# A change to a kernel

A Trainium2 kernel in raw Bass. Each change is traced through the code before it is run; then its result is given, and at the end why.

## The inputs

From the reference program:

~~~python
D_MODEL = 1024
BATCH = 1
SEQ = 128
DEPTH = 1
DEC_BATCH = 1
DEC_SEQ = 256
PAST_LEN = 128
GRID_W = 64
POOL_WIDTH = 512
POOL_GROUPS = 4
POOL_GROUP_DIM = POOL_WIDTH // POOL_GROUPS
POOL_WINDOWS = (2, 4, 8, 16)
MLSTM_HEADS = 4
MLSTM_HEAD_DIM = 128
MLSTM_WIDTH = MLSTM_HEADS * MLSTM_HEAD_DIM
MIX_WIDTH = POOL_WIDTH + MLSTM_WIDTH
N_DIR = 2
GATE_COLS = N_DIR * 2 * MLSTM_HEADS
IN_COLS = POOL_WIDTH + 4 * MLSTM_WIDTH + GATE_COLS
CHUNK = 64
N_EXPERTS = 64
TOP_K = 6
N_EXPERT_GROUPS = 8
TOPK_GROUPS = 4
EXPERT_DIM = 256
SHARED_DIM = 256
ROUTED_SCALE = 2.5
N_MOD = 6
EPS = 1e-6
kernel_name = "hybrid_pool_mlstm_moe_flow_step"
_drawn_inputs = setup_inputs
def setup_inputs(seed: int = 0) -> dict:
    key = jax.random.key(seed)
    ks = jax.random.split(key, 26)
    D = D_MODEL
    H, Dh = MLSTM_HEADS, MLSTM_HEAD_DIM
    def nrm(k, shape, s):
        return jax.random.normal(k, shape, jnp.float32) * s
    def gain(k):
        return 1.0 + nrm(k, (DEPTH, D), 0.05)
    b_i = nrm(ks[0], (DEPTH, N_DIR, 1, H), 0.1)
    b_f = 3.0 + 3.0 * jax.random.uniform(ks[1], (DEPTH, N_DIR, 1, H), jnp.float32)
    return {
        "x_prompt": nrm(ks[2], (BATCH, SEQ, D), 1.0),
        "x_sample": nrm(ks[3], (DEC_BATCH, DEC_SEQ, D), 1.0),
        "state_C": nrm(ks[4], (DEC_BATCH, DEPTH, N_DIR, H, Dh, Dh), 0.3),
        "state_n": nrm(ks[5], (DEC_BATCH, DEPTH, N_DIR, H, Dh), 0.3),
        "state_m": nrm(ks[6], (DEC_BATCH, DEPTH, N_DIR, H), 1.0),
        "c": nrm(ks[7], (DEC_BATCH, D), 1.0),
        "c_ctx": nrm(ks[8], (D,), 1.0),
        "w_ada": nrm(ks[9], (DEPTH, D, N_MOD * D), 0.5 * D ** -0.5),
        "b_ada": nrm(ks[10], (DEPTH, N_MOD * D), 0.1),
        "g_pre_mix": gain(ks[11]),
        "w_in": nrm(ks[12], (DEPTH, D, IN_COLS), D ** -0.5),
        "b_gate": jnp.concatenate([b_i, b_f], axis=2),
        "w_pool": nrm(ks[13], (DEPTH, POOL_GROUPS, POOL_GROUP_DIM, POOL_GROUP_DIM), POOL_GROUP_DIM ** -0.5),
        "pool_scale": 1.0 + nrm(ks[14], (DEPTH, POOL_WIDTH), 0.1),
        "w_out": nrm(ks[15], (DEPTH, MIX_WIDTH, D), MIX_WIDTH ** -0.5),
        "g_post_mix": gain(ks[16]),
        "g_pre_ffn": gain(ks[17]),
        "w_router": nrm(ks[18], (DEPTH, D, N_EXPERTS), D ** -0.5),
        "b_router": nrm(ks[19], (DEPTH, N_EXPERTS), 0.01),
        "w_expert_gu": nrm(ks[20], (DEPTH, N_EXPERTS, D, 2 * EXPERT_DIM), D ** -0.5),
        "w_expert_down": nrm(ks[21], (DEPTH, N_EXPERTS, EXPERT_DIM, D), EXPERT_DIM ** -0.5),
        "w_shared_gu": nrm(ks[22], (DEPTH, D, 2 * SHARED_DIM), D ** -0.5),
        "w_shared_down": nrm(ks[23], (DEPTH, SHARED_DIM, D), SHARED_DIM ** -0.5),
        "g_post_ffn": gain(ks[24]),
    }
def setup_inputs(seed=0):
    import zlib
    import numpy as np
    out = dict(_drawn_inputs(seed))
    spreads = {}
    factors = {'g_post_ffn': 4.048}
    for name, (base, spread) in spreads.items():
        noise = np.random.default_rng([zlib.crc32(name.encode()), seed]).standard_normal(out[name].shape)
        drawn = base * np.exp(spread * noise) if base else spread * noise
        out[name] = __import__('jax').numpy.asarray(drawn.astype(out[name].dtype))
    for name, factor in factors.items():
        out[name] = (out[name] * factor).astype(out[name].dtype)
    return out
~~~

## The kernel

This version passes the check below. Parts that the changes do not touch are left out, as marked.

~~~python
from contextlib import ExitStack
import numpy as np
import concourse.bass as bass
from concourse import mybir
P = 128
D = 1024
NC = D // P
T_CTX, T_LAT = 128, 256
T = T_CTX + T_LAT
NT = T // P
GRID_W = 64
WINDOWS = (2, 4, 8, 16)
H = 4
DH = 128
DV = DH + 1
MW = H * DH
# ... lines 17 to 32 left out
FIXED = 5
TRIPLES = 3
# ... lines 35 to 47 left out
def plan():
    three = list(range(FIXED, FIXED + TRIPLES))
# ... lines 50 to 68 left out
    for g in groups:
        first, made = 0, []
# ... lines 71 to 77 left out
PLAN = plan()
# ... lines 79 to 119 left out
AX = mybir.AxisListType
C_IDENT = 0
# ... lines 122 to 160 left out
    def add(self, instruction):
        instruction.then_inc(self.semaphore, 1)
        self.count = self.count + 1
    def wait(self):
        self.engine.wait_ge(self.semaphore, self.count)
    def link(self, instruction):
        self.add(instruction)
        self.wait()
def build_layer(nc, t_in, t_out):
    with ExitStack() as ctx:
        cursor = [(nc.sbuf_base + 31) // 32 * 32]
        def at(name, shape, offset, dt=F32):
            return nc.alloc_sbuf_tensor_at(name, shape, dt, offset=offset)
# ... lines 174 to 183 left out
        def sem(name):
            return ctx.enter_context(nc.semaphore(name))
# ... lines 186 to 202 left out
        tT_lo = at("tT_lo", [P, NC, T], cursor[0], F32R)
        hT_at = cursor[0]
        hT = place("hT", [P, NC, T])
        w_hi = [at(f"w_hi{k}", [P, NC // 2, MW], tail[k], F32R) for k in range(2)]
        tT_hi = [at(f"tT_hi{k}", [P, NC // 2, T], tail[2 + k], F32R) for k in range(2)]
# ... lines 208 to 217 left out
        part = at("part", [P, NE], cursor[0] + 2560)
# ... lines 219 to 231 left out
        BC = region(24576)
        Z = region(49152)
        w_gu.append(at("w_gu4", [P, NC, 2 * F], Z + 24576))
        w_dn.append(at("w_dn4", [P, 2, D], Z + 40960))
        assert cursor[0] <= nc.sbuf_usable_end, (cursor[0], nc.sbuf_usable_end)
        ident = const[:, C_IDENT:C_IDENT + P]
# ... lines 238 to 246 left out
        g_t = at("g_t", [36, T], BC + 3072)
# ... lines 248 to 251 left out
        ident_r = at("ident_r", [36, 36], BC + 23552, F32R)
        mx_hi = at("mx_hi", [36, T], BC + 3072, F32R)
# ... lines 254 to 262 stand in the diff
        w_pool = at("w_pool", [P, len(WINDOWS), P], BC + 21248)
        g_nat = at("g_nat", [36, 3, T], BC + 15104)
# ... lines 265 to 272 left out
        onehot_over = at("onehot_over", [P, NT, P], Z + 40960, F32R)
        last_sq = at("last_sq", [P, D], BC)
        last_t = [at("last_t0", [P, D], BC + 4096), at("last_t1", [P, D], Z + 24576), at("last_t2", [P, D], Z + 36864)]
        u_tok = at("u_tok", [P, NT, MW], Z)
        hsum = at("hsum", [P, NT, MW], Z)
        o_tok = at("o_tok", [P, NT, MW], Z + 6144)
        qT = at("qT", [P, H, T], Z + 12288)
        kT = at("kT", [P, H, T], Z + 18432)
        v1 = at("v1", [P, NT, H, DV], Z + 24576)
        k_tok = at("k_tok", [P, MW], Z + 30784)
        poolm = at("poolm", [P, len(WINDOWS), T_CTX + 2 * T_LAT], Z + 32832)
        c0n = at("c0n", [P, 2 * H, DV], Z + 43072)
        gT = at("gT", [P, 3, NT, 2 * H], Z + 47200)
        emT = at("emT", [P, NT, 2 * H], Z + 47488)
        modT = at("modT", [P, 2, NC, 2], Z + 47584)
# ... lines 288 to 294 stand in the diff
        h_lo = at("h_lo", [P, NT, NC, P], Z + 12288, F32R)
        gate_rows = [at("gate_ctx", [P, D], Z + 28672), at("gate_lat", [P, D], Z + 32768)]
        junk = at("junk", [P, D], Z + 36864)
        tn = at("tn", [P, D], Z + 24576)
        hp = at("hp", [P, D], Z + 28672)
# ... lines 300 to 329 left out
        def bank(b, a=0, z=512):
            return psum[:, 512 * b + a:512 * b + z]
        x_in, ct_in, const_in = sem("x_in"), sem("ct_in"), sem("const_in")
        rows_in, gate_in, pool_in = sem("rows_in"), sem("gate_in"), sem("pool_in")
# ... lines 334 to 341 left out
        dve_own, act_own = sem("dve_own"), sem("act_own")
        q_in, sel_ready, ada_part, ada_summed = sem("q_in"), sem("sel_ready"), sem("ada_part"), sem("ada_summed")
# ... lines 344 to 351 stand in the diff
            sem("gT_done"), sem("gT_ready"), sem("em_ready"), sem("ktok_done"), sem("ktok_ready"))
        w_lo_last = sem("w_lo_last")
# ... lines 354 to 391 left out
        def rows_to_dram(engine, m, first, end, semaphore):
            engine.dma_start(mod_dram[m, first:end, :].rearrange("i (j x) -> j i x", j=4), modrow[m:m + 97:32, first:end, :])\
                .then_inc(semaphore, 16)
        def row_from_dram(engine, dst, m, first, semaphore):
            engine.dma_start(dst, mod_dram[m:m + 1, first:first + 2, :].rearrange("m i x -> m (i x)").broadcast_to([P, D]))\
                .then_inc(semaphore, 16)
        w_ada = t_in["w_ada"][0].rearrange("(p c) n -> p c n", c=NC)
        w_in = t_in["w_in"][0].rearrange("(c p) n -> p c n", p=P)
# ... lines 400 to 404 left out
        COL = {"u": 0, "q": MW, "k": 2 * MW, "v": 3 * MW, "o": 4 * MW}
        order = ["a0", "a2", "q", "a1", "a3", "a4", "a5", "k", "v", "a6", "a7", "o", "u", "a8", "a9",
                 "w0", "w1", "a10", "a11", "s"]
        chunk = {name: i for i, name in enumerate(order)}
        PRE = len(order) // PSLOTS
        assert len(order) % PSLOTS == 0 and chunk["s"] % PSLOTS == PSLOTS - 1
# ... lines 411 to 432 left out
        def wait_chunk(engine, name):
            engine.wait_ge(gu_used[chunk[name] % PSLOTS], chunk[name] // PSLOTS + 1)
        def wait_unit(engine, n):
            if n in ends:
                wait_chunk(engine, ends[n])
            else:
                engine.wait_ge(z_done, n + 1 - sum(m < n for m in ends))
# ... lines 440 to 447 left out
        ON_ACT = (3, 7)
# ... lines 449 to 464 left out
        def last_low(engine, first, end, semaphore):
            s = chunk["w1"] % PSLOTS
            engine.wait_ge(w_hi_ready, LAST_HALF + 1)
            engine.tensor_tensor(w_lo[s][:, first:end, :], w_gu[s][:, first:end, :],
                                 w_hi[1][:, first - 4:end - 4, :].bitcast(F32), ALU.subtract).then_inc(semaphore, 1)
        def three(t, out, lhs, rhs, start, stop):
            t.matmul(out, lhs[0], rhs[0], start=start, stop=False)
            t.matmul(out, lhs[0], rhs[1], start=False, stop=False)
            return t.matmul(out, lhs[1], rhs[0], start=False, stop=stop)
# ... lines 474 to 478 left out
        def natural(d, tile):
            if d == 0:
                return slice(P * tile, P * tile + P)
            first = T_CTX - 1 if tile == 0 else T - 1 - P * (tile - 1)
            last = first - P
# ... lines 484 to 509 left out
        HALF = (slice(0, NC // 2), slice(NC // 2, NC))
# ... lines 511 to 515 left out
        def gu_half(s, h):
            return gu_first[s] if h is HALF[0] else gu_in[s]
# ... lines 518 to 535 left out
        def columns_of(b, c):
            first = unit[b][c, 0]
            steps = [unit[b][c, g] - first for g in (1, 2)]
            assert all(unit[b][c, g] == first + sum(d for n, d in enumerate(steps) if g >> n & 1)
# ... lines 540 to 542 left out
            at_bit = [slice(None) if 1 << (4 - n) in steps else first >> (4 - n) & 1 for n in range(5)]
# ... lines 544 to 549 left out
        def _(sp):
# ... lines 551 to 553 left out
            def constants_of_mixer():
# ... lines 555 to 557 left out
                with nc.allow_non_contiguous_dma(reason="a few hundred single values"):
                    sp.dma_start(pool_scale, t_in["pool_scale"][0].rearrange("(g e) -> e g", e=P)).then_inc(pool_in, 16)
                    sp.dma_start(c0n[:, :, DH:DV].rearrange("p r o -> p (r o)"),
# ... lines 561 to 567 stand in the diff
                if i >= PSLOTS:
                    sp.wait_ge(gu_used[s], i // PSLOTS)
                if name == "q" and "q" in issued[turn + 1:]:
# ... lines 571 to 576 left out
                if name == "a6":
# ... lines 578 to 681 left out
            for n in range(2):
                cols = slice(512 * n, 512 * (n + 1))
# ... lines 684 to 688 left out
        def _(a):
            own = Chain(a, act_own)
            a.wait_ge(zeroed, 1)
# ... lines 692 to 694 left out
            a.dma_start(const[:, :], t_in["shape_constants"]).then_inc(const_in, 16)
            own.link(a.activation(sum_sq2[:, 0:1], eps, ACT.Sqrt))
            a.wait_ge(x_in, 16 * NT)
            for i in range(NT):
                own.link(a.activation(hT[:, 0:4, 0:D // 4], x[:, i, :].rearrange("p (a b) -> p a b", a=4), ACT.Square,
                                      accum_out=sum_sq[:, i:i + 1]))
            a.activation(sum_sq, sum_sq, ACT.Sqrt, bias=eps, scale=1.0 / D).then_inc(sq_ready, 1)
            a.wait_ge(ct_in, 32)
            a.activation(scT[:, :, 0:2], ct.rearrange("p m c -> p c m"), ACT.Silu).then_inc(sc_ready, 1)
            def high(k):
                w, half = SPLIT[k]
                i = chunk[w]
                if k == 0:
                    a.wait_ge(q_in, 16)
                else:
                    a.wait_ge(gu_in[i % PSLOTS], 16 * (i // PSLOTS + 1))
                half_free(a, k)
                a.activation(w_hi[half][:, :, :], w_gu[i % PSLOTS][:, 4 * half:4 * half + 4, :], ACT.Copy)\
                    .then_inc(w_hi_ready, 1)
            high(0)
            def shifted(c):
                for m, (lo, hi) in enumerate(((0, T_CTX), (T_CTX, T))):
                    a.activation(hT[:, c, lo:hi], psum[:, T * c + lo:T * c + hi], ACT.Identity,
                                 bias=modT[:, 0, c, m:m + 1], scale=modT[:, 1, c, m:m + 1]).then_inc(h1_act, 1)
            def high_tokens(first, end):
                here = [c for c in range(end) if c in ON_ACT]
                a.wait_ge(h1_dve, 2 * (end - len(here)))
                if here:
                    a.wait_ge(h1_act, 2 * len(here))
                a.activation(tT_hi[first // 4][:, first % 4:end - 4 * (first // 4), :], hT[:, first:end, :], ACT.Copy)\
                    .then_inc(th_ready, 1)
            a.wait_ge(modT_ready, 1)
# ... lines 727 to 729 left out
            high(1)
            a.wait_ge(modT_ready, 2)
# ... lines 732 to 737 stand in the diff
                if w == "q":
                    a.activation(qT[:, i, :], bank(z_bank(n), 0, T), ACT.Copy).then_inc(z_act, 1)
                elif w == "k":
                    a.activation(kT[:, i, :], bank(z_bank(n), 0, T), ACT.Copy, scale=DH ** -0.5).then_inc(z_act, 1)
                elif w == "u":
                    a.activation(u_tok[:, i, :], bank(z_bank(n)), ACT.Copy).then_inc(z_act, 1)
# ... lines 744 to 759 stand in the diff
            for d in range(2):
                a.dma_start(t_out[4][0, 0, d].rearrange("(h o) -> h o", o=1),
                            g_b[32 * d:32 * d + H, T_CTX - 1:T_CTX]).then_inc(m_out, 16)
            a.wait_ge(mod_a_ready, 2)
# ... lines 764 to 769 stand in the diff
            a.activation(emT[:, :, :], gT[:, 1, :, :], ACT.Exp, scale=-1.0).then_inc(em_ready, 1)
            for rows, dst, src in MAXIMA:
                a.activation(mx_hi[rows, dst], g_lf[rows, src], ACT.Copy).then_inc(mxhi_ready, 1)
            high(8)
            for n in range(11, 14):
                z_evac(n)
            own.link(a.activation(sum_sq2[:, 0:1], eps, ACT.Exp))
            high(9)
# ... lines 778 to 784 stand in the diff
            def high_pool():
                a.wait_ge(yp_ready, 3)
                a.activation(tT_hi[0][:, :, :], hT[:, 0:4, :], ACT.Copy).then_inc(th_ready, 1)
            def numerators(n):
# ... lines 789 to 793 left out
                for i in range(1, NT):
                    a.activation(nd[n % 2][:, i, :], bank(7, DV * (i - 1), DV * i), ACT.Copy,
                                 scale=gT[:, 2, i, row:row + 1]).then_inc(nd_ready, 1)
                a.activation(c0n[:, row, :], bank(7, 2 * DV, 3 * DV), ACT.Copy).then_inc(c_ready, 1)
            def exponentials(n):
# ... lines 799 to 802 left out
                a.activation(kw[n % 2][:, :], k_tok[:, DH * h:DH * (h + 1)], ACT.Copy,
                             scale=gT[:, 2, 0, row:row + 1]).then_inc(kw_ready, 1)
                a.wait_ge(masked, n + 1)
                if n >= 2:
                    a.wait_ge(p_ready, n - 1)
                for b, (ks, qs) in enumerate(blocks(d)):
# ... lines 809 to 815 stand in the diff
            a.activation(hT[:, 0, :], bank(6, 0, T), ACT.Copy, scale=pool_scale[:, 0:1]).then_inc(yp_first, 1)
            exponentials(1)
# ... lines 818 to 823 left out
            for i in range(NT):
                a.wait_ge(mT_done, i + 1)
                a.activation(tT_hi[1][:, :, P * i:P * i + P], bank(6 + i % 2).rearrange("p (h t) -> p h t", h=H), ACT.Copy)\
                    .then_inc(mhi_ready, 1)
            def norm_mix(i):
# ... lines 829 to 833 left out
                a.activation(sum_sq[:, i:i + 1], sum_sq[:, i:i + 1], ACT.Sqrt, bias=eps, scale=1.0 / D)\
                    .then_inc(msq, 1)
            def norm_x1(i):
                a.wait_ge(x1_ready, i + 1)
                own.link(a.activation(junk[:, :], x[:, i, :], ACT.Square, accum_out=sum_sq2[:, i:i + 1]))
                a.activation(sum_sq2[:, i:i + 1], sum_sq2[:, i:i + 1], ACT.Sqrt, bias=eps, scale=1.0 / D)\
                    .then_inc(xsq, 1)
            def high_part(i):
                a.wait_ge(hp_ready, i + 1)
                a.activation(h_hi[:, i, :, :], hp[:, :].rearrange("p (q c) -> p c q", c=NC), ACT.Copy).then_inc(hi_ready, 1)
            def h2T_evac(i):
                for half in range(2):
                    a.wait_ge(h2T_done, 2 * i + half + 1)
                    a.activation(hT[:, 4 * half:4 * half + 4, P * i:P * i + P],
                                 bank(2 * i + half).rearrange("p (c t) -> p c t", c=4), ACT.Copy).then_inc(h2T_ready, 1)
# ... lines 849 to 856 left out
            high(12)
            high(13)
# ... lines 859 to 883 left out
            def f_first(i):
                for n in range(2):
                    a.wait_ge(f_done, 2 * i + n + 1)
                    a.activation(f_acc[:, i, 512 * n:512 * (n + 1)], bank(5 + n), ACT.Copy).then_inc(f_added, 1)
# ... lines 888 to 893 left out
            def hgT_evac(b, c):
# ... lines 895 to 902 left out
                a.activation(dst, src, ACT.Copy).then_inc(hgT_ready, 1)
# ... lines 904 to 907 left out
            def y_high(s_last, loads, source=Y):
                a.wait_ge(dn_used[s_last], loads + dn_base(s_last))
                a.activation(y_hi[:, :], bank(source, 0, 1024), ACT.Copy).then_inc(yhi_ready, 1)
            def y_high_halves(s_last, loads, source=Y):
                a.wait_ge(first_half_done, 1)
                a.activation(y_hi[:, 0:512], bank(source), ACT.Copy).then_inc(yhi_ready, 1)
                a.wait_ge(dn_used[s_last], loads + dn_base(s_last))
                a.activation(y_hi[:, 512:1024], bank(source + 1), ACT.Copy).then_inc(yhi_ready, 1)
# ... lines 916 to 942 left out
            def over(jj, q):
                p = jj * 2 + (GROUPS + q)
                loads = jj + (loads_of(2 * q + 1) + 1)
                for n in range(2):
                    a.wait_ge(hgT_done, p * 2 + (NC * NB - 2 * GROUPS + n + 1))
                    a.activation(hgT_over[:, 4 * n:4 * n + 4, :], bank(n).rearrange("p (c s) -> p c s", c=4), ACT.Copy)\
# ... lines 949 to 952 left out
            def squares(i, tile):
                own.link(a.activation(last_sq[:, :], tile, ACT.Square, accum_out=sum_sq[:, i:i + 1]))
                a.activation(sum_sq[:, i:i + 1], sum_sq[:, i:i + 1], ACT.Sqrt, bias=eps, scale=1.0 / D)\
# ... lines 956 to 959 left out
            with a.If(n_pairs < 1):
                a.wait_ge(f_added, FIRST_ADDED)
                for c in range(5):
                    a.activation(f_hi[:, c, :], f_acc[:, c // 2, 512 * (c % 2):512 * (c % 2 + 1)], ACT.Copy)\
# ... lines 964 to 990 left out
        def _(v):
# ... lines 992 to 995 left out
            v.memset(eps, EPS).then_inc(zeroed, 1)
            own.add(v.memset(modrow[:, :, :], 0.0))
            v.memset(grow[:, :, :, :], 0.0).then_inc(zeroed, 1)
# ... lines 999 to 1021 stand in the diff
                return v.scalar_tensor_tensor(modrow[:, i:i + 2, :], modrow[:, i:i + 2, :], 1.0, grow[:, g, :, :],
                                              ALU.add, ALU.mult)
            def modulation(half):
                ada_evac(half)
                ada_evac(2 + half)
                v.wait_ge(mod_ready, 2 * half + 2)
# ... lines 1028 to 1030 left out
                v.tensor_copy(modT[:, :, 4 * half:4 * half + 4, :],
                              bank(6, P, P + 32).rearrange("p (a c m) -> p a c m", a=2, c=NC)[:, :, 4 * half:4 * half + 4, :])\
                    .then_inc(modT_ready, 1)
                v.wait_ge(modT_ready, half + 1)
            def shifted(c):
                if c + 1 in ON_ACT:
                    v.wait_ge(h1_act, 2 * ON_ACT.index(c + 1) + 2)
                for m, (lo, hi) in enumerate(((0, T_CTX), (T_CTX, T))):
                    v.tensor_scalar(hT[:, c, lo:hi], psum[:, T * c + lo:T * c + hi], modT[:, 1, c, m:m + 1],
                                    modT[:, 0, c, m:m + 1], ALU.mult, ALU.add).then_inc(h1_dve, 1)
            def low_tokens(n):
                first, end = PARTS[n]
                v.wait_ge(th_ready, n + 1)
                v.tensor_tensor(tT_lo[:, first:end, :], hT[:, first:end, :],
                                tT_hi[first // 4][:, first % 4:end - 4 * (first // 4), :].bitcast(F32), ALU.subtract)\
                    .then_inc(tl_ready, 1)
            for half in range(2):
                modulation(half)
                for c in range(4 * half, 4 * half + 3):
# ... lines 1050 to 1052 left out
            def ada_sums(i, c_first=0, c_end=NC):
                n = chunk[f"a{i}"]
                s = n % PSLOTS
                done = 15 * sorted(ada_acc).index(i)
                if c_first == 0:
# ... lines 1058 to 1076 stand in the diff
                            continue
                        v.wait_ge(ada_part, done + 2 * (c - 1) + m + 1)
                        if (c, m) == (NC - 1, 1):
                            v.wait_ge(ada_part, done + 15)
# ... lines 1081 to 1094 stand in the diff
                for tile in range(NT):
                    ins = v.tensor_scalar(dst[32:36, P * tile:P * tile + P],
                                          bank(6, 0, T)[64 * b + 32:64 * b + 36, natural(1, tile)],
                                          b_gate[32:36, b:b + 1], None, ALU.add)
                    own.add(ins)
            own.wait()
            v.scalar_tensor_tensor(g_t[:, :], g_lf[:, :], -1.0, g_lf[:, :], ALU.mult, ALU.max).then_inc(abs_ready, 1)
            own.link(v.tensor_scalar(g_lf[:, :], g_lf[:, :], 0.0, None, ALU.min))
            v.wait_ge(soft_ready, 1)
            own.link(v.tensor_tensor(g_lf[:, :], g_lf[:, :], g_t[:, :], ALU.subtract))
# ... lines 1105 to 1108 left out
            own.link(v.tensor_tensor(g_u[:, :], g_in[:, :], g_b[:, :], ALU.subtract))
            for (lo, hi), init in zip(SEG, (0.0, m0)):
                own.add(v.tensor_tensor_scan(g_mx[:, lo:hi], g_u[:, lo:hi], g_u[:, lo:hi], init, ALU.max, ALU.max))
            own.wait()
# ... lines 1113 to 1127 stand in the diff
                    .then_inc(z_dve, 1)
            ada_sums(6, 5)
            v.wait_ge(gT_done, 1)
            v.tensor_copy(gT[:, :, :, :].rearrange("p a i r -> p (a i r)"), bank(1, T, T + 72)).then_inc(gT_ready, 1)
            ada_evac(5)
            ada_sums(7)
            ada_sums(8, 0, 6)
            ada_evac(6)
            ada_evac(7)
            ada_sums(8, 6)
            ada_sums(9)
            ada_evac(8)
# ... lines 1140 to 1145 left out
            def pool_out(g):
                v.wait_ge(yp_done, g + 1)
                v.tensor_scalar(hT[:, g, :], bank(6 + g % 2, 0, T), pool_scale[:, g:g + 1], None, ALU.mult)\
                    .then_inc(yp_ready, 1)
            def modulations():
                v.wait_ge(mod_ready, 10)
# ... lines 1152 to 1222 left out
            for i in range(NT):
                v.wait_ge(mhi_ready, i + 1)
                v.tensor_tensor(tT_lo[:, 4:8, P * i:P * i + P], bank(6 + i % 2).rearrange("p (h t) -> p h t", h=H),
                                tT_hi[1][:, :, P * i:P * i + P].bitcast(F32), ALU.subtract).then_inc(mT_ready, 1)
# ... lines 1227 to 1277 left out
            v.wait_ge(mod_ready, 12)
# ... lines 1279 to 1360 left out
            def first_onehot(j, columns, last=False):
                for column in columns:
                    r, first, n = PLAN[j][column]
# ... lines 1364 to 1422 left out
            v.tensor_scalar(diag_s[:, :], ident[0:NE, 0:NE], items[0:NE, 1:2], None, ALU.mult).then_inc(order_item_ready, 1)
# ... lines 1424 to 1447 left out
            def over_items():
# ... lines 1449 to 1465 left out
                v.tensor_scalar(diag_r[:, :], ident[:, 0:N_OVER + 2], items[:, 1:2], None, ALU.mult).then_inc(item_ready, 1)
# ... lines 1467 to 1473 left out
            def low_y(p, source=Y):
                v.wait_ge(yhi_ready, p + 1)
                v.tensor_tensor(y_lo[:, :], bank(source, 0, 1024), y_hi[:, :].bitcast(F32), ALU.subtract).then_inc(y_ready, 1)
            def low_y_halves(source):
                for n in range(2):
                    cols = slice(512 * n, 512 * (n + 1))
                    v.wait_ge(yhi_ready, GROUPS + n)
                    v.tensor_tensor(y_lo[:, cols], bank(source + n), y_hi[:, cols].bitcast(F32), ALU.subtract).then_inc(y_ready, 1)
# ... lines 1482 to 1564 left out
            def result(i, made):
# ... lines 1566 to 1568 left out
                for cols in [slice(0, D)] if i < NT - 1 else [slice(0, 512), slice(512, D)]:
# ... lines 1570 to 1588 left out
            with v.If(n_pairs < 1):
                own.link(v.tensor_copy(ident_f[:, :], ident))
                for c in range(5):
                    cols = slice(512 * (c % 2), 512 * (c % 2 + 1))
                    v.wait_ge(fhi_ready, c + 1)
                    v.tensor_tensor(f_lo[:, c // 2, cols], f_acc[:, c // 2, cols], f_hi[:, c, :].bitcast(F32), ALU.subtract)\
# ... lines 1595 to 1599 left out
            with v.Else():
# ... lines 1601 to 1617 left out
                closing([first for first, _ in CLOSING])
        @block.gpsimd
        def _(g):
            g.wait_ge(zeroed, 2)
            ada_rows = t_in["b_ada"][0].rearrange("(i j x) -> j i x", i=12, j=4)
            for m in range(2):
                g.dma_start(modrow[m:m + 97:32, :, :], ada_rows).then_inc(rows_in, 16)
                for n, name in enumerate(("g_pre_mix", "g_post_mix", "g_pre_ffn")):
                    g.dma_start(grow[m:m + 97:32, n, :, :], t_in[name][0].rearrange("(i j x) -> j i x", i=2, j=4))\
# ... lines 1627 to 1633 stand in the diff
                        .then_inc(gate_in, 16)
                    g.dma_start(m0[32 * d:32 * d + H, :], t_in["state_m"][0, 0, d].rearrange("(h o) -> h o", o=1))\
                        .then_inc(gate_in, 16)
# ... lines 1637 to 1641 left out
            for n, (rows, dst, src) in enumerate(MAXIMA):
                g.tensor_tensor(mx_lo[rows, dst], g_lf[rows, src], mx_hi[rows, dst].bitcast(F32), ALU.subtract)\
# ... lines 1644 to 1648 left out
            g.tensor_tensor(tT_lo[:, 0:4, :], hT[:, 0:4, :], tT_hi[0][:, :, :].bitcast(F32), ALU.subtract).then_inc(tl_ready, 1)
# ... lines 1650 to 1654 left out
            for m in range(2):
                for k, first in enumerate((4, 8, 6)):
                    row_from_dram(g, bc[:, 3 * m + k, :], m, first, bc_in[m])
# ... lines 1658 to 1672 left out
        def _(t):
            def ada(i):
                n = chunk[f"a{i}"]
                s = n % PSLOTS
# ... lines 1677 to 1683 stand in the diff
                for c in range(NC):
                    for j in range(4):
                        ins = t.matmul(bank(b, P * (i % 4), P * (i % 4) + P)[32 * j:32 * j + 32, :],
                                       scT[:, c, :], w_gu[s][:, c, P * j:P * j + P],
                                       start=(c == 0), stop=(c == NC - 1), tile_position=(0, 32 * j))
                ins.then_inc(gu_used[s], 1)
# ... lines 1690 to 1696 stand in the diff
                for m in range(2):
                    for j in range(4):
                        ins = t.matmul(ada_out(i)[32 * j:32 * j + 32, :],
                                       sel[:, m, :], ada_acc[i][:, m, P * j:P * j + P],
                                       start=(m == 0), stop=(m == 1), tile_position=(0, 32 * j))
                ins.then_inc(ada_summed, 1)
            t.wait_ge(const_in, 16)
            for i in range(NT):
                t.wait_ge(xn_ready, i + 1)
                for c in range(NC):
                    ins = t.transpose(psum[:, T * c + P * i:T * c + P * i + P], xn[:, i, P * c:P * c + P], ident)
            ada(0)
            ada(2)
# ... lines 1710 to 1713 left out
            def modulation_T(half):
                t.wait_ge(mod_a_ready, half + 1)
                if half:
                    t.wait_ge(modT_ready, half)
                for i in (half, 2 + half):
                    ins = t.matmul(bank(6, P + 8 * i, P + 8 * i + 8), modrow[:, i, :],
                                   ident.rearrange("p (j r) -> p j r", j=4)[:, :, 0:2], start=True, stop=True)
                ins.then_inc(modT_done, 1)
            modulation_T(0)
            keep_warm(3)
            WI_TI, WI_TL, WL_TI = range(3)
            def q_part(h, half, product, js):
                s = chunk["q"] % PSLOTS
                cols = slice(DH * h, DH * (h + 1))
                for j in js:
                    c = 4 * half + j
                    w = w_lo[s][:, c, cols] if product == WL_TI else w_hi[half][:, j, cols]
                    x_part = tT_lo[:, c, :] if product == WI_TL else tT_hi[half][:, j, :]
# ... lines 1732 to 1734 left out
            def q_high(heads, half):
                t.wait_ge(w_hi_ready, half + 1)
                for n, js in enumerate(((0, 1), (2, 3))):
# ... lines 1738 to 1743 stand in the diff
                        q_part(h, half, WI_TL, js)
            def q_low(heads, half):
                t.wait_ge(w_lo_ready, half + 1)
                for h in heads:
                    ins = q_part(h, half, WL_TI, range(4))
# ... lines 1749 to 1765 stand in the diff
                s = chunk[w] % PSLOTS
                for half in range(2):
                    t.wait_ge(w_lo_ready, SPLIT.index((w, half)) + 1)
                    for n in units:
                        i = z_units[n][1]
                        prior = before(n)
                        if half == 0 and prior is not None:
                            if prior in by_act:
                                t.wait_ge(z_act, by_act.index(prior) + 1)
                            else:
                                t.wait_ge(z_dve, by_dve.index(prior) + 1)
                        for j in range(4):
                            c = 4 * half + j
                            if w == "k":
                                cols = slice(DH * i, DH * (i + 1))
                                ins = three(t, bank(z_bank(n), 0, T), (w_hi[half][:, j, cols], w_lo[s][:, c, cols]),
                                            (tT_hi[half][:, j, :], tT_lo[:, c, :]), c == 0, c == NC - 1)
                            else:
                                cols = slice(P * i, P * (i + 1))
                                ins = three(t, bank(z_bank(n)), (tT_hi[half][:, j, cols], tT_lo[:, c, cols]),
                                            (w_hi[half][:, j, :], w_lo[s][:, c, :]), c == 0, c == NC - 1)
                        if half:
# ... lines 1788 to 1793 stand in the diff
                for h in range(H):
# ... lines 1795 to 1814 stand in the diff
                    keys_T()
# ... lines 1816 to 1831 stand in the diff
            t.wait_ge(mod_ready, 8)
            def differences(g):
                if g >= 2:
                    t.wait_ge(dT_ready, g - 1)
                cols = slice(P * g, P * g + P)
# ... lines 1837 to 1842 left out
            def pooled(g):
                t.wait_ge(dT_ready, g + 1)
                if g == 0:
                    t.wait_ge(mod_ready, 10)
# ... lines 1847 to 1859 left out
            def minus_maxima(n):
# ... lines 1861 to 1863 left out
                q = slice(32 * d, 32 * d + H)
# ... lines 1865 to 1867 left out
            ada_total(9)
# ... lines 1869 to 1959 left out
            EVERY = [(i, part) for i in range(NT) for part in (h_hi, h_lo)]
            def gather(b, c, products=range(2 * NT)):
# ... lines 1962 to 1964 left out
                for n in products:
                    i, part = EVERY[n]
# ... lines 1967 to 1988 left out
            t.wait_ge(mod_ready, 12)
# ... lines 1990 to 2289 left out
def kernel(**inputs):
# ... lines 2291 to 2298 left out
    for key, a in arrays.items():
        t_in[key[3:]] = nc.dram_tensor(key, a.shape, mybir.dt.from_np(a.dtype), kind="ExternalInput").ap()
# ... lines 2301 to 2304 left out
~~~

## The check

Each version is built for the chip and then run in the instruction-level simulator with its race detector on. The run must end, and the outputs must be finite and agree with the reference within bounds. A version can fail by a data race, a semaphore race, a deadlock, NaN or inf, wrong values, a read of memory that it has not written, or a refusal by the build. The simulator fills memory that was never written with NaN and refuses most reads of bytes that still belong to an earlier tile. The race detector takes semaphore waits and drains, with what follows from them, as order. Queue order serves between TensorE's matmuls and transposes, except in the row-tile case below; on another engine it does not order a compute instruction's write after an earlier compute instruction's read, whatever the distance. It also counts as data races, when nothing orders them, two engines on one PSUM bank and 32-partition quadrant, reads included; two matmuls from different row tiles of one tiling mode into one bank and quadrant; and two Pool instructions in which different Q7 cores both read or both write the same 16 partitions, the cores being counted from each operand's start partition. A wait on an engine's compute instruction covers its earlier compute instructions. Most reads of SBUF or PSUM bytes last written under another tensor's name are refused, padding included.

## Change 1, to the kernel above

~~~diff
--- before.py
+++ after.py
@@ -254,9 +254,10 @@
         mx_lo = at("mx_lo", [36, T], BC + 4608, F32R)
         nd = [at("nd0", [P, NT, DV], BC + 6144), at("nd1", [P, NT, DV], BC + 7712)]
         kw = [at("kw0", [P, DH], BC + 10816), at("kw1", [P, DH], BC + 11328)]
-        wg_hi = at("wg_hi", [P, NC, P], BC + 12288, F32R)
-        wg_lo = at("wg_lo", [P, NC, P], BC + 16384, F32R)
-        wgs = at("wgs", [P, NC, 16], BC + 20480)
+        gate_part = at("gate_part", [P, T], BC + 12288)
+        gate_sum = at("gate_sum", [P, P], BC + 13824)
+        gate_row = at("gate_row", [P, 32], BC + 14336)
+        wgs = at("wgs", [P, NC, 32], BC + 16384)
         e_t = [at("e0", [P, 4, P], BC + 15104), at("e1", [P, 4, P], BC + 17152)]
         p_t = [at("p0", [P, 4, P], BC + 19200), at("p1", [P, 4, P], BC + 21248)]
         dT = [at("dT0", [P, T], BC + 6144), at("dT1", [P, T], BC + 7712)]
@@ -288,7 +289,7 @@
         def ada_out(i):
             return bank(5 if i in (5, 7) else 6 if i == 9 else 1, 0, P)
         sel = at("sel", [P, 2, 32], BC + 23296)
-        ada_acc = {4: at("ada_acc4", [P, 2, 512], Z), 5: at("ada_acc5", [P, 2, 512], Z + 4096),
+        ada_acc = {5: at("ada_acc5", [P, 2, 512], Z + 4096),
                    6: at("ada_acc6", [P, 2, 512], BC + 10240), 7: at("ada_acc7", [P, 2, 512], Z),
                    8: at("ada_acc8", [P, 2, 512], BC + 6144), 9: at("ada_acc9", [P, 2, 512], BC + 10240)}
         h_hi = at("h_hi", [P, NT, NC, P], Z, F32R)
@@ -344,8 +345,8 @@
         zeroed, sc_ready, sq_ready, xn_ready = sem("zeroed"), sem("sc_ready"), sem("sq_ready"), sem("xn_ready")
         mod_ready, modT_done, modT_ready = sem("mod_ready"), sem("modT_done"), sem("modT_ready")
         mod_a_ready, h1_act, h1_dve = sem("mod_a_ready"), sem("h1_act"), sem("h1_dve")
-        wgp_ready, gates_done, z_done, z_act, z_dve = (
-            sem("wgp_ready"), sem("gates_done"), sem("z_done"), sem("z_act"), sem("z_dve"))
+        gates_done, z_done, z_act, z_dve = sem("gates_done"), sem("z_done"), sem("z_act"), sem("z_dve")
+        gate_part_done, gate_part_ready = sem("gate_part_done"), sem("gate_part_ready")
         abs_ready, soft_ready, scans_ready, w_ready, nat_ready = (
             sem("abs_ready"), sem("soft_ready"), sem("scans_ready"), sem("w_ready"), sem("nat_ready"))
         gT_done, gT_ready, em_ready, ktok_done, ktok_ready = (
@@ -561,7 +562,7 @@
                                 t_in["state_n"][0, 0].rearrange("d h k -> k (d h)")).then_inc(state_in, 16)
                 sp.dma_start(w_router[:, :, :], t_in["w_router"][0].rearrange("(p c) n -> p c n", c=NC)).then_inc(router_in, 16)
                 sp.dma_start(b_router[:, :], t_in["b_router"][0:1, :].broadcast_to([P, NE])).then_inc(router_in, 16)
-            issued = ["a0", "a2", "q", "a1", "a3", "q", "a4", "k", "v", "a5", "a6", "o", "a7"] + order[chunk["u"]:]
+            issued = ["a0", "a2", "q", "a1", "a3", "q", "k", "a4", "v", "a5", "a6", "o", "a7"] + order[chunk["u"]:]
             for turn, name in enumerate(issued):
                 i = chunk[name]
                 s = i % PSLOTS
@@ -732,6 +733,8 @@
             shifted(7)
             high_tokens(*PARTS[2])
             high_tokens(*PARTS[3])
+            a.wait_ge(gate_part_done, 1)
+            a.activation(gate_part[:, :], bank(3, 0, T), ACT.Copy).then_inc(gate_part_ready, 1)
             def z_evac(n):
                 w, i = z_units[n]
                 wait_unit(a, n)
@@ -744,16 +747,12 @@
                 else:
                     a.activation(o_tok[:, i, :], bank(z_bank(n)), ACT.Sigmoid).then_inc(z_act, 1)
             high(2)
+            a.wait_ge(abs_ready, 1)
+            own.link(a.activation(g_t[:, :], g_t[:, :], ACT.Exp, scale=-1.0))
+            a.activation(g_t[:, :], g_t[:, :], ACT.Ln, bias=1.0).then_inc(soft_ready, 1)
             for n in range(4):
                 z_evac(n)
             high(3)
-            a.wait_ge(abs_ready, 1)
-            own.link(a.activation(g_t[:, :], g_t[:, :], ACT.Exp, scale=-1.0))
-            a.activation(g_t[:, :], g_t[:, :], ACT.Ln, bias=1.0).then_inc(soft_ready, 1)
-            high(4)
-            for n in range(4, 8):
-                z_evac(n)
-            high(5)
             a.wait_ge(scans_ready, 1)
             a.activation(g_t[:, 0:T_CTX], g_u[:, 0:T_CTX], ACT.Exp, bias=g_lf[:, T_CTX - 1:T_CTX]).then_inc(w_ready, 1)
             a.activation(g_t[:, T_CTX:T], g_lf[:, T_CTX:T], ACT.Exp, bias=m0).then_inc(w_ready, 1)
@@ -764,6 +763,10 @@
             for m in range(2):
                 a.dma_start(grow[m:m + 97:32, 0, :, :], t_in["g_post_ffn"][0].rearrange("(i j x) -> j i x", i=2, j=4))\
                     .then_inc(grow2_in, 16)
+            high(4)
+            for n in range(4, 8):
+                z_evac(n)
+            high(5)
             high(6)
             high(7)
             a.wait_ge(gT_ready, 1)
@@ -778,7 +781,7 @@
             a.wait_ge(ktok_done, 1)
             a.activation(k_tok[:, :], bank(0), ACT.Copy).then_inc(ktok_ready, 1)
             high(10)
-            a.wait_ge(ada_summed, 4)
+            a.wait_ge(ada_summed, 3)
             for n in range(14, 17):
                 z_evac(n)
             high(11)
@@ -809,7 +812,7 @@
                     src = em[d][:, qs, :] if ks == qs else bank(4 + d, P * qs, P * qs + P)
                     ins = a.activation(e_t[n % 2][:, b, :], src, ACT.Exp, bias=gT[:, 0, ks, row:row + 1])
                 ins.then_inc(e_ready, 1)
-            a.wait_ge(ada_summed, 6)
+            a.wait_ge(ada_summed, 5)
             a.wait_ge(pool_in, 48)
             exponentials(0)
             a.wait_ge(yp_done, 1)
@@ -999,23 +1002,28 @@
             own.link(v.memset(sel[:, :, :], 0.0))
             for m in range(2):
                 v.memset(sel[:, m, m:m + 1], 1.0).then_inc(sel_ready, 1)
-            own.add(v.memset(wg_hi[:, :, :].bitcast(F32), 0.0))
-            own.add(v.memset(wg_lo[:, :, :].bitcast(F32), 0.0))
+            v.memset(wgs[:, :, :], 0.0).then_inc(zeroed, 1)
+            own.add(v.memset(gate_sum[:, :], 0.0))
             own.add(v.memset(v1[:, :, :, DH:DV], 1.0))
             own.wait()
             v.wait_ge(sq_ready, 1)
             own.link(v.reciprocal(rstd, sum_sq))
             for i in range(NT):
                 v.tensor_scalar(xn[:, i, :], x[:, i, :], rstd[:, i:i + 1], None, ALU.mult).then_inc(xn_ready, 1)
+            v.wait_ge(const_in, 16)
+            own.link(v.tensor_reduce(gate_row[:, :], ident.rearrange("p (j r) -> p r j", j=4), AX.X, ALU.add))
+            for d in range(2):
+                v.tensor_copy(gate_sum[:, :].rearrange("p (g d r) -> p g d r", g=2, d=2)[:, :, d, 0:H],
+                              gate_row[:, 8 * d:8 * d + 8].rearrange("p (g h) -> p g h", g=2)).then_inc(sel_ready, 1)
             def ada_evac(i):
                 if i == 0:
                     v.wait_ge(rows_in, 16 * 8)
                 if i in ada_acc:
-                    v.wait_ge(ada_summed, i - 3)
+                    v.wait_ge(ada_summed, i - 4)
                     v.tensor_tensor(modrow[:, i, :], ada_out(i), modrow[:, i, :], ALU.add)                        .then_inc(mod_ready, 1)
                     return
                 wait_chunk(v, f"a{max(i, 2 + i % 2)}")
-                b = 6 + i % 2
+                b = 0 if i == 4 else 6 + i % 2
                 v.tensor_tensor(modrow[:, i, :], bank(b, P * (i % 4), P * (i % 4) + P), modrow[:, i, :], ALU.add)\
                     .then_inc(mod_ready, 1)
             def one_plus(i, g):
@@ -1058,19 +1066,15 @@
                     v.wait_ge(gu_in[s], 16 * (n // PSLOTS + 1))
                     if i >= 6:
                         wait_chunk(v, f"a{i - 1}")
-                    if i == 4:
-                        v.wait_ge(h1_act, 2 * len(ON_ACT))
-                    elif i == 5:
+                    if i == 5:
                         v.wait_ge(z_act, 4)
                     elif i == 6:
                         v.wait_ge(gates_done, 1)
-                    elif i == 7:
-                        v.wait_ge(ada_summed, 1)
                     elif i == 9:
-                        v.wait_ge(ada_summed, 3)
+                        v.wait_ge(ada_summed, 2)
                 for c in range(c_first, c_end):
                     for m in range(2):
-                        part = bank((4 if i == 4 else 6) + m)
+                        part = bank(6 + m)
                         out, w, k = part if c < NC - 1 else ada_acc[i][:, m, :], w_gu[s][:, c, :], scT[:, c, m:m + 1]
                         if c == 0:
                             v.tensor_scalar(out, w, k, None, ALU.mult).then_inc(ada_part, 1)
@@ -1081,14 +1085,6 @@
                         ins = v.scalar_tensor_tensor(out, w, k, part, ALU.mult, ALU.add)
                         ins.then_inc(*((gu_used[s], 1) if (c, m) == (NC - 1, 1) else (ada_part, 1)))
             v.wait_ge(gate_in, 16 * 5)
-            for d in range(2):
-                for g in range(2):
-                    here = slice(64 * g + 32 * d, 64 * g + 32 * d + H)
-                    there = slice(8 * d + 4 * g, 8 * d + 4 * g + H)
-                    own.link(v.tensor_copy(wg_hi[:, :, here], wgs[:, :, there]))
-                    v.tensor_tensor(wg_lo[:, :, here], wgs[:, :, there], wg_hi[:, :, here].bitcast(F32), ALU.subtract)\
-                        .then_inc(wgp_ready, 1)
-            ada_sums(4)
             v.wait_ge(gates_done, 1)
             for b, dst in enumerate((g_in, g_lf)):
                 own.add(v.tensor_scalar(dst[0:32, :], bank(6, 0, T)[64 * b:64 * b + 32, :], b_gate[0:32, b:b + 1], None, ALU.add))
@@ -1113,15 +1109,15 @@
             own.add(v.tensor_scalar(g_lf[:, :], g_mx[:, :], -1.0, None, ALU.mult))
             own.wait()
             v.tensor_tensor(g_b[:, :], g_b[:, :], g_mx[:, :], ALU.add).then_inc(scans_ready, 1)
-            ada_sums(5)
+            ada_evac(4)
             v.wait_ge(scans_ready, 1)
             v.wait_ge(w_ready, 2)
             for n, rows in enumerate((g_u, g_b, g_t)):
                 v.tensor_copy(g_nat[0:32, n, :], rows[0:32, :]).then_inc(nat_ready, 1)
                 v.tensor_copy(g_nat[32:36, n, 0:T_CTX], rows[32:36, natural(1, 0)]).then_inc(nat_ready, 1)
                 v.tensor_copy(g_nat[32:36, n, T_CTX:T], rows[32:36, T - 1:T_CTX - 1:-1]).then_inc(nat_ready, 1)
+            ada_sums(5)
             ada_sums(6, 0, 5)
-            ada_evac(4)
             for n in range(8, 11):
                 wait_unit(v, n)
                 v.tensor_copy(v1[:, z_units[n][1], :, 0:DH], bank(z_bank(n)).rearrange("p (h e) -> p h e", h=H))\
@@ -1627,7 +1623,8 @@
                         .then_inc(rows_in, 16)
             low(g, 0)
             g.wait_ge(gu_in[3], 16)
-            g.dma_start(wgs[:, :, :], w_in[:, :, 5 * MW:5 * MW + 16]).then_inc(gate_in, 16)
+            g.wait_ge(zeroed, 3)
+            g.dma_start(wgs[:, :, 0:16], w_in[:, :, 5 * MW:5 * MW + 16]).then_inc(gate_in, 16)
             with nc.allow_non_contiguous_dma(reason="a few single gate and state values"):
                 for d in range(2):
                     g.dma_start(b_gate[32 * d:32 * d + H, :], t_in["b_gate"][0, d].rearrange("g h -> h g"))\
@@ -1677,7 +1674,7 @@
                 if i == 0:
                     t.wait_ge(sc_ready, 1)
                 t.wait_ge(gu_in[s], 16 * (n // PSLOTS + 1))
-                b = 6 + i % 2
+                b = 0 if i == 4 else 6 + i % 2
                 if i >= 4:
                     t.wait_ge(mod_ready, max(i - 1, 4))
                     t.wait_ge(z_act, min(i - 1, 4))
@@ -1690,7 +1687,7 @@
             def ada_total(i):
                 wait_chunk(t, f"a{i}")
                 t.wait_ge(sel_ready, 2)
-                t.wait_ge(mod_ready, i if i == 4 else min(i - 1, 7))
+                t.wait_ge(mod_ready, min(i - 1, 7))
                 t.wait_ge(z_act, 8)
                 if i >= 6:
                     t.wait_ge(gT_ready, 1)
@@ -1738,6 +1735,7 @@
                     t.wait_ge(th_ready, 2 * half + 2 if half == 0 else 2 * half + n + 1)
                     for h in heads:
                         q_part(h, half, WI_TI, js)
+            def q_high_low(heads, half):
                 for n, js in enumerate(((0, 1), (2, 3))):
                     t.wait_ge(tl_ready, 2 * half + n + 1)
                     for h in heads:
@@ -1749,17 +1747,36 @@
                     if half:
                         ins.then_inc(gu_used[chunk["q"] % PSLOTS] if h == H - 1 else z_done, 1)
                 return ins
+            def gate_parts():
+                t.wait_ge(gate_in, 16 * 5)
+                t.wait_ge(h1_dve, 2 * (NC - len(ON_ACT)))
+                t.wait_ge(h1_act, 2 * len(ON_ACT))
+                for c in range(NC):
+                    j = c % 4
+                    ins = t.matmul(bank(3, 0, T)[32 * j:32 * j + 32, :], wgs[:, c, :], hT[:, c, :],
+                                   start=(c < 4), stop=(c >= 4), tile_position=(0, 32 * j))
+                ins.then_inc(gate_part_done, 1)
+            def gates():
+                t.wait_ge(gate_part_ready, 1)
+                t.wait_ge(sel_ready, 4)
+                t.wait_ge(modT_ready, 2)
+                t.matmul(bank(6, 0, T), gate_sum[:, :], gate_part[:, :], start=True, stop=True).then_inc(gates_done, 1)
             def q_chunk():
                 q_high((0, 1, 2), 0)
                 ada(1)
+                q_high_low((0, 1, 2), 0)
+                ada(3)
                 q_low((0, 1), 0)
-                ada(3)
+                modulation_T(1)
                 q_low((2,), 0)
-                modulation_T(1)
                 t.wait_ge(mod_ready, 4)
                 q_high((3,), 0)
+                q_high_low((3,), 0)
                 q_low((3,), 0).then_inc(half_used, 1)
+                gate_parts()
                 q_high(range(H), 1)
+                gates()
+                q_high_low(range(H), 1)
                 q_low(range(H), 1)
             def z_chunk(w):
                 units = [n for n, (name, _) in enumerate(z_units) if name == w]
@@ -1788,6 +1805,18 @@
                             ins.then_inc(gu_used[s] if n in ends else z_done, 1)
                     if half == 0:
                         ins.then_inc(half_used, 1)
+                        if w == "v":
+                            gates_T()
+            def gates_T():
+                t.wait_ge(w_ready, 2)
+                t.wait_ge(nat_ready, 9)
+                for a_ in range(3):
+                    for tile in range(NT):
+                        col = T + 24 * a_ + 8 * tile
+                        ins = t.matmul(bank(1, col, col + 2 * H), g_nat[:, a_, P * tile:P * tile + P],
+                                       ident[0:36, 0:64].rearrange("p (d r) -> p d r", d=2)[:, :, 0:H],
+                                       start=True, stop=True)
+                ins.then_inc(gT_done, 1)
             def keys_T():
                 t.wait_ge(z_act, 8)
                 t.wait_ge(abs_ready, 1)
@@ -1795,20 +1824,12 @@
                     ins = t.transpose(bank(0, DH * h, DH * (h + 1)), kT[:, h, 0:P], ident)
                 ins.then_inc(ktok_done, 1)
             for w in "qkvou":
-                if w == "k":
-                    wait_chunk(t, "a4")
                 if w == "q":
                     q_chunk()
                 else:
                     z_chunk(w)
                 if w == "q":
-                    t.wait_ge(wgp_ready, 4)
-                    for c in range(NC):
-                        ins = three(t, bank(6, 0, T), (wg_hi[:, c, :], wg_lo[:, c, :]),
-                                    (tT_hi[c // 4][:, c % 4, :], tT_lo[:, c, :]), c == 0, c == NC - 1)
-                    ins.then_inc(gates_done, 1)
-                if w == "k":
-                    ada_total(4)
+                    ada(4)
                 if w == "o":
                     ada_total(6)
                     ada_total(7)
@@ -1816,16 +1837,6 @@
                 if w == "u":
                     ada_total(8)
                 if w == "v":
-                    t.wait_ge(mod_ready, 5)
-                    t.wait_ge(w_ready, 2)
-                    t.wait_ge(nat_ready, 9)
-                    for a_ in range(3):
-                        for tile in range(NT):
-                            col = T + 24 * a_ + 8 * tile
-                            ins = t.matmul(bank(1, col, col + 2 * H), g_nat[:, a_, P * tile:P * tile + P],
-                                           ident[0:36, 0:64].rearrange("p (d r) -> p d r", d=2)[:, :, 0:H],
-                                           start=True, stop=True)
-                    ins.then_inc(gT_done, 1)
                     ada_total(5)
             t.wait_ge(pool_in, 48)
             t.wait_ge(z_act, 14)
~~~

### Trace

**Step 1. Hunks in order.**
- Allocation: `wg_hi`/`wg_lo` go. `gate_part` is at BC+12288, `gate_sum` at BC+13824, `gate_row` at BC+14336, and `wgs` (32 wide) at BC+16384.
- `ada_acc` loses key 4.
- Semaphores: `wgp_ready` goes; `gate_part_done` and `gate_part_ready` come.
- SP issue order: k before a4.
- Scalar: bank 3 is evacuated to `gate_part`. The softplus moves ahead of `z_evac(0..3)`. `high(4)`, `z_evac(4..7)` and `high(5)` move after `w_ready`. The `ada_summed` waits become 3 and 5.
- Vector: memsets of `wgs` and `gate_sum`; construction of `gate_sum`; `ada_evac(4)` from bank 0; no `ada_sums(4)`; `ada_sums(5)` after `g_nat`.
- Pool: waits `zeroed` 3, then loads 16 of the 32 columns.
- Tensor: `ada(4)` in bank 0, `gate_parts` in bank 3, `gates` in bank 6, the q chunk reordered, `gates_T` between the halves of v.

**Step 2. New bytes.** `gate_part` is 384*4 = 1536 bytes, ending at 13824. `gate_sum` is 512 bytes, ending at 14336. `gate_row` ends at 14464. `wgs` is 8*32*4 = 1024 bytes, ending at 17408. All four lie inside the old 12288..20992 span of the gate weights. `g_nat` covers 15104..19712 and so overlaps `wgs`. Vector writes it after `v.wait_ge(gates_done, 1)`, and the matmul that raises that semaphore follows `gate_parts` on the TensorE, whose matmuls complete in order. `ada_acc6` covers 10240..14336, over `gate_part` and `gate_sum`. Both are last read by the `gates_done` matmul, and `elif i == 6` waits for it.

**Step 3. Is all of `wgs` written before use?** The memset raises `zeroed` to 3 (eps 1, grow 2). Pool waits for 3 and then writes columns 0..15. TensorE waits `gate_in` 80, which is one weight load plus two times two small ones, so every DMA has landed. Columns 16..31 are zero. No NaN enters the array.

**Step 4. Does the summing matrix select the right rows?** `ident.rearrange("p (j r) -> p r j", j=4)` summed over j gives `gate_row[p, r]` = 1 when p mod 32 = r. For d=1, g=1, h=0 the source is column 8+4 = 12 and the destination is 64+32 = 96. The removed code had here=96 and there=12. For d=0, g=0 both are 0. The output shapes [P,2,4] agree. The reduction is linked before the copies. The memset of `gate_sum` is covered by `own.wait()`. `sel_ready` runs 1, 2 (sel), 3, 4 (gate_sum), all from Vector, so `wait 4` and the old `wait 2` mean what they say.

**Step 5. `gate_parts` in bank 3.** For c=0..3 each quadrant j starts a group; c=4..7 adds to the same quadrant. Each output starts at partition 32j, which matches `tile_position=(0, 32 * j)`. `first_mm` clears only the quadrants that it writes, so the four starts do not disturb each other. All have row tile 0. Bank 3 previously held hT source floats 1536..2047, that is c=4 and part of c=5. The waits are `h1_dve` 2*6=12 and `h1_act` 4, so all readers have finished and hT is complete.

Could a q head occupy bank 3? `z_bank` is left out. Heads 0..2 start in half 0, while banks 3..5 still hold sources. Head 3 starts only after `mod_ready` 4, the evacuation of a1 and a3 from bank 7, which suggests 0, 1, 2 and 7. The wait of `ada_sums(5)` on `z_act` 4 before it uses banks 6 and 7 fits that.

**Step 6. `gates`.** It waits `gate_part_ready`, `sel_ready` 4 and `modT_ready` 2. Bank 6 held a0/a2 (evacuated before `mod_ready` 4) and the modT columns (read before `modT_ready` 2). The moving width is 384 and both operands are fp32 in SBUF. TensorE work queued later follows the Scalar read of bank 3, since `gates` waited for it.

**Step 7. Cycle between engines?** Scalar waits `gate_part_done`, raised after `half_used` and needing only hT and the gate loads. Then `high(2)` needs q's first half used, which is earlier, and k's DMA, which needs slot 3 freed by a1. Then `abs_ready` needs `gates_done`, which stands before `q_high_low(range(H), 1)` and needs no z evacuation. Next `z_evac(0..3)` needs q to finish, and `high(3)` follows. Vector's half-1 `low_tokens` precede its gate section. The loop is open.

**Step 8. The q order.** Each head still gets TI, TL, low in half 0 and the same in half 1. The flags in `q_part` are left out but unchanged. Moving `modulation_T(1)` ahead of `q_low` asks only for `mod_a_ready` 2, after `ada(1)` and `ada(3)`, both now earlier.

**Step 9. a4 with four slots.** a4 is index 5, slot 1. `ada(4)` waits `gu_in[1]` 32, `mod_ready` 4 and `z_act` min(3,4)=3. The third is enough for a bank 0 held by one of heads 0..2. It raises `gu_used[1]` to 2, and `wait_chunk(v, "a4")` asks 5//4+1=2. a6 reloads after that 2. Both sides use bank 0, columns 0..127. `mod_ready` becomes 5 at `ada_evac(4)`, as before.

**Step 10. Renumbered counts.** Totals run 5, 6, 7, 8, 9 giving 1..5. `i - 4` gives 1 for i=5 and 5 for i=9. `u_tok` at Z overlaps accumulators 5 and 7; Scalar waits 3. Accumulator 9 reuses 6's bytes and waits 2. `ada_part` bases start at 0 for i=5 through the sorted keys. Removing the i=7 wait goes with the vanished accumulator 4, which shared Z.

**Step 11. `gates_T`, bank 1, columns 384..455.** The old site was behind `ada_total(4)` with `z_act` 8. The new one waits only `w_ready` 2 and `nat_ready` 9, and Scalar's k evacuations now come after `w_ready`. Does a k unit live in bank 1? That would be a PE write against a Scalar read in one bank. Equally, a k unit in bank 0 would overwrite a4 before Vector reads it. The deciding `z_bank` lines are left out. The old code let k start only after a4's partial sums left banks 4 and 5, so k uses those. With bank 3 freed by the copy to `gate_part` and bank 2 by q, the set 2..5 is consistent. `ada_total(6)` writes bank 1 after `gT_ready` with no o wait, and keys use bank 0, so o seems to avoid both. `z_act` 8 is explained by bank 5 and by kT itself. The printed lines show no conflict.

**Step 12. g_nat and the rest.** Vector writes nine `nat_ready` pieces before `ada_sums(5)`; `gates_T` asks for exactly nine, and its inputs do not depend on v's second half. `keys_T` in bank 0 follows totals that need `mod_ready` 5, hence a4's read.

**Step 13. Weighing.** No certain fault appeared. The riskiest access is `gates_T` in bank 1 beside Scalar's k reads, with a4 in bank 0 next to it; their safety rests on the unseen bank table. The riskiest visible new read, bank 3 reused for gates, is closed by `t.wait_ge(h1_act, 2 * len(ON_ACT))` and its Vector twin. The forecast is a pass, with a data race as the alternative.

Verdict before the run: it passes the check (chance of passing: 76 in 100).

### Result

The version read memory that it had not written, or went out of bounds.

~~~text
RuntimeError: Attempt to read data for sbuf tensor hT_73 (id: 30) accessed memory that's potentially conflicting with
  - tT_lo_72 (line 173, 
~~~

## Trying a fix

The message, cut after "(line 173,", refuses a read of `hT_73` because its bytes conflict with `tT_lo_72`. `tT_lo` is placed at `cursor[0]`, and `hT_at = cursor[0]` precedes `hT = place(...)`, so both 8*384 arrays cover the same bytes. `low_tokens` subtracts `tT_hi` from `hT` and writes the result in place as `tT_lo`. TensorE waits for the first two parts in `q_high_low` before it reaches `gate_parts`, so chunks 0 to 3 are no longer `hT` when the change's matmul reads `hT[:, c, :]`. Step 5 checks only that `hT` was completed. The gates need a source that survives: `tT_hi` plus `tT_lo`, after `tl_ready` 4. Moving the reads earlier would make all of `low_tokens` wait for the gate loads and free PSUM. No other printed read added by the change takes `hT`.

~~~diff
--- before.py
+++ after.py
@@ -1752,8 +1752,11 @@
                 t.wait_ge(h1_dve, 2 * (NC - len(ON_ACT)))
                 t.wait_ge(h1_act, 2 * len(ON_ACT))
+                t.wait_ge(tl_ready, 4)
                 for c in range(NC):
                     j = c % 4
-                    ins = t.matmul(bank(3, 0, T)[32 * j:32 * j + 32, :], wgs[:, c, :], hT[:, c, :],
-                                   start=(c < 4), stop=(c >= 4), tile_position=(0, 32 * j))
+                    t.matmul(bank(3, 0, T)[32 * j:32 * j + 32, :], wgs[:, c, :], tT_hi[c // 4][:, j, :].bitcast(F32),
+                             start=(c < 4), stop=False, tile_position=(0, 32 * j))
+                    ins = t.matmul(bank(3, 0, T)[32 * j:32 * j + 32, :], wgs[:, c, :], tT_lo[:, c, :].bitcast(F32),
+                                   start=False, stop=(c >= 4), tile_position=(0, 32 * j))
                 ins.then_inc(gate_part_done, 1)
             def gates():
~~~

Both halves are read under the names that wrote them, and their sum is the old `hT`. `tl_ready` 4 needs only `high_tokens` and `low_tokens`, which stand before Scalar's `gate_part_done` wait and Vector's gate section, so no cycle should form. Each quadrant still has one start. The risks are the fp32 view of F32R tiles in a matmul and a hidden second fault: `gates_T` in bank 1 or `a4` in bank 0 against units placed by the left-out bank table. Chance of passing: 70 in 100.

The patched version passed the check.

The run confirms that the gates can be formed from `tT_hi` and `tT_lo`; the patched version was not run on a chip. The patch cures the fault and keeps the narrow gate weights. It gives up an overlap: half 1 of `q_high` now queues behind `tl_ready` 4, and bank 3 takes 16 matmuls instead of 8. The forecast's place for `low_tokens` on Vector rests on left-out calls and is only likely.

## Why change 1 failed

The check's rule decides: most reads of bytes last written under another tensor's name are refused, and this matmul's read of `hT` is one of them. Before the change the gates were safe because `three` took `tT_hi` and `tT_lo`. For c = 4..7 no printed wait held `low_tokens` back until TensorE had read. A chip would be harmed: chunks 0..3 would feed only residuals into the gates, giving finite wrong values (not run).

The trace in hindsight. Step 5 went wrong. It closed with "all readers have finished and hT is complete", from `h1_dve` 12 and `h1_act` 4. Those counts show that hT was once fully written, not that it still holds tokens. The step checked bank 3, the destination, and never the SBUF bytes of the moving operand.

The shared `cursor[0]`, and the `tl_ready` waits in the q sequence placed before `gate_parts()`, would have shown it.

In step 7, "needing only hT and the gate loads" holds for the waits that `gate_parts` adds, but a free loop of waits says nothing of the contents. Step 8 says that `modulation_T(1)` asks only for `mod_a_ready` 2, but its code also waits for `modT_ready` 1; this had no part in the failure. Step 2 looked only for overlaps of the new buffers with others, not at the tensor that the new matmul reads. Step 13 repeats step 5's error when it calls the new read closed by the `h1_act` wait and its Vector twin.

Step 11's worry over `gates_T` in bank 1 and a4 in bank 0 was left open. The patched version leaves that code unchanged and passed, which suggests that there is no conflict there.

To carry over. When a change adds a read of a tensor or moves one, look up that tensor's offset and any second name placed there. Check that the alias is not written between the tensor's last write and the read, and that its next write is ordered after the read; a "written" count does not show this.
